# A change to a kernel

A Trainium2 kernel in raw Bass. Each change is traced through the code before it is run; then its result is given, and at the end why.

## The inputs

From the reference program:

~~~python
D_MODEL = 1024
BATCH = 1
SEQ = 256
DEPTH = 2
GRID_W = 64
CTX_LEN = 256
F_GROUPS = 4
F_GROUP_DIM = D_MODEL // 8
F_WIDTH = F_GROUPS * F_GROUP_DIM
HEAD_DIM = 64
N_HEADS = (D_MODEL // 2) // HEAD_DIM
N_KV_HEADS = N_HEADS // 4
GQ = N_HEADS // N_KV_HEADS
Q_WIDTH = N_HEADS * HEAD_DIM
KV_WIDTH = N_KV_HEADS * HEAD_DIM
KV_START = F_WIDTH + Q_WIDTH
MIX_IN = F_WIDTH + Q_WIDTH + 2 * KV_WIDTH
MIX_OUT = F_WIDTH + Q_WIDTH
Q_BLOCK = 128
ROPE_THETA = 10000.0
AXIS_ROT_DIM = HEAD_DIM // 2
ATTN_SCALE = HEAD_DIM ** -0.5
D_INNER = 2 * D_MODEL
SSM_HEAD_DIM = 64
N_SSM_HEADS = D_INNER // SSM_HEAD_DIM
N_GROUPS = 4
HEADS_PER_GROUP = N_SSM_HEADS // N_GROUPS
D_STATE = 128
D_CONV = 5
CONV_PAD = D_CONV // 2
CONV_DIM = D_INNER + 2 * N_GROUPS * D_STATE
SSM_IN = D_INNER + CONV_DIM + 2 * N_SSM_HEADS
CHUNK = 128
DT_MIN = 0.001
DT_MAX = 0.1
A_MIN = 1.0
A_MAX = 16.0
D_FF = 2816
N_EXPERTS = 8
TOP_K = 2
D_FF_EXPERT = 3584
N_EVEN = (DEPTH + 1) // 2
N_ODD = DEPTH // 2
~~~

The reference program's inputs, by name, type and shape:

~~~text
x: float32 [1, 256, 1024]
c: float32 [1, 1024]
ctx: float32 [1, 256, 1024]
c_ctx: float32 [1024]
ada_w: float32 [2, 1024, 6144]
ada_b: float32 [2, 6144]
norm_w: float32 [2, 4, 1024]
mix_in_w: float32 [1, 1024, 1280]
q_norm_w: float32 [1, 64]
k_norm_w: float32 [1, 64]
mix_out_w: float32 [1, 1024, 1024]
ffn_gu_w: float32 [1, 1024, 5632]
ffn_down_w: float32 [1, 2816, 1024]
ssm_in_w: float32 [1, 1024, 5184]
ssm_conv_w: float32 [1, 5, 3072]
ssm_conv_b: float32 [1, 3072]
ssm_dt_bias: float32 [1, 2, 32]
ssm_a_log: float32 [1, 2, 32]
ssm_d: float32 [1, 32]
ssm_norm_w: float32 [1, 2048]
ssm_out_w: float32 [1, 2048, 1024]
router_w: float32 [1, 1024, 8]
moe_gu_w: float32 [1, 8, 1024, 7168]
moe_down_w: float32 [1, 8, 3584, 1024]
~~~

## The kernel

This version passes the check below. Parts that the changes do not touch are left out, as marked.

~~~python
from contextlib import ExitStack
import numpy as np
import concourse.bass as bass
from concourse import mybir
P = 128
D_MODEL = 1024
SEQ = 256
CTX_LEN = 256
GRID_W = 64
F_GROUPS = 4
F_GROUP_DIM = D_MODEL // 8
F_WIDTH = F_GROUPS * F_GROUP_DIM
# ... lines 13 to 20 left out
N_GROUPS = 4
# ... lines 22 to 33 left out
UNIT = 2048
PIECE = 1024
RAW = 6
SPL = 4
# ... lines 38 to 53 left out
GROUP_UNITS = 5
# ... lines 55 to 57 left out
S_Z = S_FFN + 4 * FFN_STEPS
S_DT = S_Z + 2
S_GRP = S_DT + 1
S_SSMOUT = S_GRP + N_GROUPS * GROUP_UNITS - 2
S_MOE = S_SSMOUT + 2 * U_MIXOUT
# ... lines 63 to 113 left out
def build(nc, A, out):
    es = ExitStack()
    with es:
        def sb(name, shape, dt=F32):
            return es.enter_context(nc.sbuf_tensor(name, shape, dt))
        def sem(name):
            return es.enter_context(nc.semaphore(name))
        bank = [es.enter_context(nc.psum_tensor(f"bank{i}", [P, 512], F32)) for i in range(8)]
        raw = sb("raw", [P, RAW, UNIT])
        hi = sb("hi", [P, SPL, PIECE], F32R)
        lo = sb("lo", [P, SPL, PIECE], F32R)
# ... lines 125 to 212 left out
        def hcol(q):
            return raw[:, FFN_SLOTS + q // 4, (q % 4) * 512:(q % 4 + 1) * 512] if q < 16 else \
# ... lines 215 to 225 left out
        sx = Arena(0, raw[:, RAW // 2:, :].rearrange("p a b -> p (a b)"), RAW // 2 * UNIT)
# ... lines 227 to 263 left out
        lgc = o0.take(8)
        lg = v3(o0.take(16), 2)
        top = v3(o0.take(16), 2)
        idxf = v3(o0.take(16), 2)
        sel12 = o0.take(32).rearrange("p (b c n) -> p b c n", b=2, c=2)
        sel1, sel2 = sel12[:, :, 0, :], sel12[:, :, 1, :]
        comb = v3(o0.take(16), 2)
        mask = v3(o0.take(16), 2)
        posm = v3(o0.take(16), 2)
        posm2 = v3(o0.take(16), 2)
        gd, ge, gs, g1, g2 = (o0.take(2) for _ in range(5))
        most_f = o0.take(1)
        pick16 = v3(o0.take(128).bitcast(BF16), 2)
        tok_n = o0.take(1)
        tok16 = o0.take(2).bitcast(BF16)[:, 0:2]
        xg_rows = mptmp
        xn_rows = nc.dram_tensor("xn_rows", (SEQ, D_MODEL), F32, kind="Internal").ap()
        first_cap, row_of, pick = (v3(o0.take(16), 2) for _ in range(3))
        w1, w2, r1, r2 = (o0.take(2) for _ in range(4))
        row_idx = sb("row_idx", [P, 5], I32)
        from_tok = row_idx[:, 4:5]
        moe_rows = nc.dram_tensor("moe_rows", ((N_EXPERTS - 1) * P, D_MODEL), F32, kind="Internal").ap()
        idx8 = sb("idx8", [P, 2, 8], U32)
        cnt = sb("cnt", [P, 9], I32)
        raw_landed = [sem(f"raw_landed{i}") for i in range(RAW)]
        hi_ready, lo_ready, piece_used = sem("hi_ready"), sem("lo_ready"), sem("piece_used")
        m_hi, m_lo, m_used = sem("m_hi"), sem("m_lo"), sem("m_used")
        ada_used, ada_part, ada_col, ada_done = (sem(n) for n in ("ada_used", "ada_part", "ada_col", "ada_done"))
        wsum_landed = [sem(f"wsum_landed{i}") for i in range(2)]
        wsum_used = sem("wsum_used")
        ld_x, ld_ctx, ld_con, ld_first, ld_vec, ld_qkw, ld_ssm, ld_rw = (
            sem(n) for n in ("ld_x", "ld_ctx", "ld_con", "ld_first", "ld_vec", "ld_qkw", "ld_ssm", "ld_rw"))
        zeroed, vec_t, vec_cols, sc_ready = (
            sem(n) for n in ("zeroed", "vec_t", "vec_cols", "sc_ready"))
        mod_ready = sem("mod_ready")
        n_ss, n_rms, n_rstd, xn_ready, xt_done, xmod_done, xsplit_hi, xsplit_done = (
            sem(n) for n in ("n_ss", "n_rms", "n_rstd", "xn_ready", "xt_done", "xmod_done", "xsplit_hi", "xsplit_done"))
        lin_evac = sem("lin_evac")
        dft_t1, dft_t1s, dft_out, dft_hi, dft_lo = (sem(n) for n in ("dft_t1", "dft_t1s", "dft_out", "dft_hi", "dft_lo"))
        qk_v, qk_ss, qk_rms, qk_ready, qk_t, qk_tc = (
            sem(n) for n in ("qk_v", "qk_ss", "qk_rms", "qk_ready", "qk_t", "qk_tc"))
        at_s, at_m, at_mx, at_exp, at_r, at_nrm, at_t, at_pt, at_pv, at_oh, at_ol = (
            sem(n) for n in ("at_s", "at_m", "at_mx", "at_exp", "at_r", "at_nrm", "at_t", "at_pt", "at_pv", "at_oh", "at_ol"))
        grow_t, grow_ready = sem("grow_t"), sem("grow_ready")
        po_ss, po_rms, po_rstd, po_t, po_done = (sem(n) for n in ("po_ss", "po_rms", "po_rstd", "po_t", "po_done"))
# ... lines 309 to 315 stand in the diff
        pr_copy, cv_v, cv_acc, cv_out, tr_t, tr_copy, cb_t, cb_m = (
            sem(n) for n in ("pr_copy", "cv_v", "cv_acc", "cv_out", "tr_t", "tr_copy", "cb_t", "cb_m"))
        zs_done = sem("zs_done")
        xe_ready, st_t, st_v, st_done = (sem(n) for n in ("xe_ready", "st_t", "st_v", "st_done"))
        bc_t, ce_exp, sg_ready, mt_exp, mt_ready, ce_ready, yy_t = (
            sem(n) for n in ("bc_t", "ce_exp", "sg_ready", "mt_exp", "mt_ready", "ce_ready", "yy_t"))
        gy_v, gy_done, gq_done, gn_t, gn_copy, gn_rms, gn_rstd, gf_v, gf_hi, gf_done = (
            sem(n) for n in ("gy_v", "gy_done", "gq_done", "gn_t", "gn_copy", "gn_rms", "gn_rstd", "gf_v", "gf_hi", "gf_done"))
        lg_t, rt_v, rt_e, rt_t, rt_done = (sem(n) for n in ("lg_t", "rt_v", "rt_e", "rt_t", "rt_done"))
        slot_ready, gat_t, gat_mod, gat_hi, gat_lo, gs_ready, gs_t, gT_ready, cmb_t, cmb_add = (
            sem(n) for n in ("slot_ready", "gat_t", "gat_mod", "gat_hi", "gat_lo", "gs_ready", "gs_t", "gT_ready", "cmb_t", "cmb_add"))
        rw_scaled, lg_const, rt_cnt = (sem(n) for n in ("rw_scaled", "lg_const", "rt_cnt"))
        so_half, o_sq, o_ev, ph_t, x_half = (sem(n) for n in ("so_half", "o_sq", "o_ev", "ph_t", "x_half"))
        e_sq = sem("e_sq")
        rx_t, rx_act, rx_dve = (sem(n) for n in ("rx_t", "rx_act", "rx_dve"))
        stored, first_added = sem("stored"), sem("first_added")
        rows_out, row_ready, rows_in = sem("rows_out"), sem("row_ready"), sem("rows_in")
        idx_t, fetch_ready, xrows_moved = (sem(n) for n in ("idx_t", "fetch_ready", "xrows_moved"))
        vstep, astep = sem("vstep"), sem("astep")
        ssg = [st1, st2, ssg2, sc[:, :, :].rearrange("p k n -> p (k n)")]
        def unit_of_split(s):
            return 2 * ADA_FIRST + s if s < S_MIXOUT else s + 2 * N_RAW_ADA + U_MIXIN % 2
        def unit_of_ada(a):
            return 2 * a if a < ADA_FIRST else 2 * a + U_MIXIN + U_MIXIN % 2
        U_MOE = unit_of_split(S_MOE)
        def wcols(w, c0, n):
            return w.rearrange("(t p) n -> p t n", p=P)[:, :, c0:c0 + n]
        def slot(u):
            ffn_u, first_u, end_u = (unit_of_split(s) for s in (S_FFN, S_Z, S_SSMOUT))
            if u < ffn_u:
                return u % RAW
            if u < first_u:
                return (u - ffn_u) % FFN_SLOTS
            if u < end_u + RAW:
                return (u - first_u) % (RAW // 2)
            return (u - end_u - RAW // 2) % RAW
        def raw_ada(a):
            s = slot(unit_of_ada(a))
            return raw[:, s:s + 2, :].rearrange("p s n -> p (s n)").rearrange("p (t n) -> p t n", t=KC)
        def rawv(u, t):
            return raw[:, slot(u), :].rearrange("p (t n) -> p t n", t=t)
        order_moe = moe_order(MOE_STEPS)
        def pos_of(order):
            return {k: i for i, k in enumerate(order)}
        pos_moe = pos_of(order_moe)
# ... lines 361 to 407 left out
            return (0, 1) if a - N_ADA // 2 < ADA_FIRST else (0,)
        def pair_of(j):
            return ITERS[2 * j:2 * j + 2] if 0 <= j < N_PAIRS else []
        NQ = 8
        NST, NEV = 6, 4
        ST_BLOCKS = ((2, 3, 0), (3, 2, 1))
        CONV_X, CONV_B, CONV_C = range(4), 4, 5
        def unit_heads(g, q):
            d, hp = divmod(q, 4)
            return d, hp, d * N_SSM_HEADS + g * HPG + 2 * hp
        def state_of(d, b):
            return hst[d][b if d == 0 else 1 - b]
        ssd_order = []
        for g in range(N_GROUPS + 1):
            if g < N_GROUPS:
                ssd_order += [("x", g, 0), ("x", g, 1), ("bc", g, 0)]
            if g >= 2:
                ssd_order += [("z", g - 1, 0), ("z", g - 1, 1)]
        ssd_at = {key: n for n, key in enumerate(ssd_order)}
        assert len(ssd_order) == S_SSMOUT - S_GRP
        def conv_unit(g, i):
            return ssd_at[("x", g, i // 2) if i < 4 else ("bc", g, 0)]
        SLOTS = 10
        def used_by(g, k):
            if g < 0:
                return 2 * S_GRP + min(k, 6)
            if g == 0:
                return 2 * S_GRP + 6 + min(k, 6)
            a = 2 * S_GRP + 12 + 10 * (g - 1)
            if g < N_GROUPS - 1:
                return a + k
            return a + min(k, 4) + max(0, k - 6)
        LIN_MIXOUT = U_MIXIN * NBLK
        LIN_SSMOUT = LIN_MIXOUT + 2 * NBLK
        P_MIXOUT, N_MIXOUT = 2 * S_MIXOUT, 4 * U_MIXOUT
        RT_N = 1
        def is_pair_unit(s):
            return S_GRP <= s < S_SSMOUT and ssd_order[s - S_GRP][0] == "bc"
        signals = {unit_of_ada(a): 16 for a in range(N_RAW_ADA)}
        signals.update({unit_of_split(s): 32 if is_pair_unit(s) else 16 for s in range(S_MOE)})
        landed, total = {}, [0] * RAW
        for u in sorted(signals):
            total[slot(u)] += signals[u]
            landed[u] = total[slot(u)]
        PER_SLOT = 16 * (MOE_UNITS // RAW)
# ... lines 453 to 460 stand in the diff
        J_SLOTS, J_GATHER = 3, 5
        C_MOE, Y_MOE = FFN_CHUNKS, 8
        def wait_from(eng, s, n):
            if not isinstance(n, int) or n > 0:
                eng.wait_ge(s, n)
        def ffn_bank(j, i):
            return bank[4 * (j % 2) + i]
        block = es.enter_context(nc.Block())
        @block.sync
        def _(sp):
            owner = {}
            def free(u):
                if slot(u) in owner:
                    kind, n = owner[slot(u)]
                    if kind == "ada":
                        sp.wait_ge(ada_used, n + 1)
                    else:
                        sp.wait_ge(lo_ready, 2 * (n + 1))
            def load(u, kind, n, dst, src):
                free(u)
                sp.dma_start(dst, src).then_inc(raw_landed[slot(u)], 16)
                owner[slot(u)] = (kind, n)
            def load_ada(a0, a1):
                for a in range(a0, a1):
                    l, c = divmod(a, N_ADA // 2)
                    u = unit_of_ada(a)
                    free(u + 1)
                    load(u, "ada", a, raw_ada(a), wcols(A["ada_w"][l], c * ACOL, ACOL))
                    owner[slot(u + 1)] = ("ada", a)
            def load_cols(s, w, c0, n=UCOL):
                u = unit_of_split(s)
                load(u, "split", s, rawv(u, 8)[:, :, 0:n], wcols(w, c0, n))
            load_ada(0, 2)
            sp.dma_start(xres[:, :, :], A["x"].rearrange("o (b p) n -> p (o b) n", p=P)).then_inc(ld_x, 16)
            load_ada(2, ADA_FIRST)
            for i in range(U_MIXIN):
                load_cols(S_MIXIN + i, A["mix_in_w"][0], i * UCOL)
                if i == 0:
                    sp.dma_start(xctx, A["ctx"].rearrange("o (b p) n -> p (o b) n", p=P)).then_inc(ld_ctx, 16)
            sp.dma_start(first, A["first"]).then_inc(ld_first, 16)
            sp.dma_start(qkw[:, 0, :], A["q_norm_w"][0].partition_broadcast(P)).then_inc(ld_qkw, 16)
            sp.dma_start(qkw[:, 1, :], A["k_norm_w"][0].partition_broadcast(P)).then_inc(ld_qkw, 16)
            load_ada(ADA_FIRST, N_RAW_ADA)
            for i in range(2 * U_MIXOUT):
                half, kh = divmod(i % U_MIXOUT, 2)
                u = unit_of_split(S_MIXOUT + i)
# ... lines 507 to 529 left out
            for i in range(2 * FFN_STEPS):
                s = S_FFN + 2 * FFN_STEPS + i
                u, r = unit_of_split(s), i % FFN_STEPS * UCOL
# ... lines 533 to 538 left out
            load_cols(S_DT, w_in, D_INNER + CONV_DIM, 2 * N_SSM_HEADS)
            for n, (kind, g, i) in enumerate(ssd_order):
                s = S_GRP + n
                if kind == "bc":
                    u = unit_of_split(s)
                    load(u, "split", s, rawv(u, 8)[:, :, 0:P], wcols(w_in, b0 + g * P, P))
                    sp.dma_start(rawv(u, 8)[:, :, P:2 * P], wcols(w_in, c0 + g * P, P)).then_inc(raw_landed[slot(u)], 16)
# ... lines 546 to 553 left out
            for i in range(2 * U_MIXOUT):
# ... lines 555 to 559 left out
                u = unit_of_split(S_SSMOUT + i)
                load(u, "split", S_SSMOUT + i, rawv(u, 4),
# ... lines 562 to 564 left out
            def expert_weights(e, it, first, keep=False):
                gu = A["moe_gu_w"][0][bass.ds(e, 1)].rearrange("o k n -> (o k) n")
                dn = A["moe_down_w"][0][bass.ds(e, 1)].rearrange("o k n -> (o k) n")
                for i, (k, j, h) in enumerate(order_moe):
                    u = U_MOE + i
                    if keep and i == 2 * RAW:
                        sp.wait_ge(y_evac, Y_MOE + 2 * it)
                        sp.dma_start(moe_rows.rearrange("(e p) n -> e p n", p=P)[bass.ds(e - 1, 1)].rearrange("o p n -> (o p) n"),
                                     yexp).then_inc(rows_out, 16)
                    if first and i < RAW:
                        sp.wait_ge(lo_ready, 2 * (S_MOE + i - RAW + 1))
                    else:
                        sp.wait_ge(m_lo, it * MOE_PIECES + 2 * (i - RAW + 1))
                    if k == "d":
                        r = j * MCOL + h * (MCOL // 2)
                        sp.dma_start(rawv(u, 2), dn[r:r + MCOL // 2, :].rearrange("(t p) n -> p t n", p=P)
                                     ).then_inc(raw_landed[slot(u)], 16)
                    else:
                        c = j * MCOL + (D_FF_EXPERT if k == "u" else 0)
                        sp.dma_start(rawv(u, 4), wcols(gu[h * 4 * P:(h + 1) * 4 * P, :], c, MCOL)
                                     ).then_inc(raw_landed[slot(u)], 16)
            expert_weights(0, 0, True)
            with sp.Fori(1, N_EXPERTS) as e:
                expert_weights(e, e, False, True)
            sp.wait_ge(rt_done, RT_N)
            most = sp.value_load(cnt[0:1, 8:9], min_val=0, max_val=2 * P)
            with sp.If(most > CAP):
                with sp.Fori(0, N_EXPERTS) as e:
                    n = sp.value_load(cnt[0:1, bass.ds(e, 1)], min_val=0, max_val=2 * P)
                    with sp.If(n > CAP):
                        expert_weights(e, e + N_EXPERTS, False)
                    with sp.Else():
                        for k in range(RAW):
                            s = raw_landed[slot(U_MOE + k)]
                            sp.wait_ge(s, landed_moe(k, e + N_EXPERTS) - 16)
                            sp.sem_inc(s, PER_SLOT)
            rows = out.rearrange("o (b p) n -> p (o b) n", p=P)
            sp.wait_ge(first_added, 1)
            sp.dma_start(rows[:, 0, :], xres[:, 0, :]).then_inc(stored, 16)
            for half in range(2):
                o = slice(half * 512, (half + 1) * 512)
                sp.wait_ge(po_done, 11 + half)
                sp.dma_start(rows[:, 1, o], xres[:, 1, o]).then_inc(stored, 16)
            sp.wait_ge(stored, 48)
        @block.gpsimd
# ... lines 610 to 635 stand in the diff
                    pool.tensor_tensor(dst.rearrange("p (h q) -> p h q", h=HPG),
                                       xtok[g % 2][:, blk, :].rearrange("p (h q) -> p h q", h=HPG),
                                       scale[:, blk, a:a + HPG].unsqueeze(2).to_broadcast((P, HPG, 64)),
                                       ALU.mult).then_inc(done, 1)
                def xE_(k):
                    d, j = divmod(k, 3)
                    n = g * NST + k
                    if n >= 2:
                        pool.wait_ge(st_t, n - 1)
                    scaled_x(xE[k % 2], ST_BLOCKS[d][j], eE, d, xe_ready)
                def ce_(q):
                    pool.wait_ge(ce_exp, g * NQ + q + 1)
                    pool.tensor_tensor(v3(ce[q % 2], 2), v3(ce[q % 2], 2),
# ... lines 649 to 680 stand in the diff
            for n in range(1, N_EXPERTS):
                pool.wait_ge(fetch_ready, n + 2)
                pool.wait_ge(gat_t, 2 * n)
                pool.indirect_dma_start(out=xg_rows, out_offset=None, in_=xn_rows,
                                        in_offset=bass.IndirectOffsetOnAxis(ap=from_tok, axis=0)
                                        ).then_inc(xrows_moved, 16)
            pool.wait_ge(po_done, 10)
            pool.wait_ge(row_ready, 1)
            pool.wait_ge(rows_out, 16 * (N_EXPERTS - 1))
            for i, t in enumerate((yout, rows2)):
                for b in range(2):
                    pool.indirect_dma_start(out=t[:, b, :], out_offset=None, in_=moe_rows,
                                            in_offset=bass.IndirectOffsetOnAxis(ap=row_idx[:, 2 * i + b:2 * i + b + 1], axis=0)
                                            ).then_inc(rows_in, 16)
            pool.wait_ge(po_t, 9)
            pool.tensor_tensor(xres[:, 0, :], xres[:, 0, :], mptmp, ALU.add).then_inc(first_added, 1)
        @block.tensor
        def _(pe):
            mm = pe.matmul
            def tok3(o, a_hi, a_lo, w_hi, w_lo, first, last, group=True):
                kw = {} if group else {"skip_group_check": True}
                mm(o, a_hi, w_hi, start=first, stop=False, **kw)
                mm(o, a_hi, w_lo, start=False, stop=False, **kw)
                return mm(o, a_lo, w_hi, start=False, stop=last, **kw)
            def fill(o, n):
                for _ in range(n):
                    mm(o, ident, con[:, 0:256], start=True, stop=True)
            def wpart(p, t, n, off=0, width=None):
                a = t * n + off
                return hi[:, p % SPL, a:a + (width or n)], lo[:, p % SPL, a:a + (width or n)]
            pe.wait_ge(ld_vec, 16 * 7)
            pe.wait_ge(ld_con, 16)
            for t, n, c in ((vb, 96, 0), (va, 120, 1), (vc, 120, 2)):
                pe.transpose(bank[5 + c][:, 0:n], t[0:n, :], ident[0:n, 0:n]).then_inc(vec_t, 1)
            def ada_a(a):
                u = unit_of_ada(a)
                pe.wait_ge(raw_landed[slot(u)], landed[u])
                if a == 0:
                    pe.wait_ge(sc_ready, 2)
                if a > 0:
                    pe.wait_ge(ada_part, a)
                w = raw_ada(a)
                for k in range(KC):
                    for g in range(4):
                        m = mm(bank[6][32 * g:32 * g + 32, 0:P], sc[:, k, :], w[:, k, g * P:(g + 1) * P],
# ... lines 726 to 751 left out
            def mix_in(u, h, blocks):
# ... lines 753 to 769 left out
                if blocks[-1] == NBLK - 1:
                    m.then_inc(piece_used, 1)
# ... lines 772 to 888 left out
            def mix_out(i):
# ... lines 890 to 901 left out
                m.then_inc(piece_used, 1)
# ... lines 903 to 920 left out
            def up(j, kind, n0, n1):
                for h in range(2):
# ... lines 923 to 934 left out
                    if n1 == 4 * P:
                        m.then_inc(piece_used, 1)
            def down(q):
# ... lines 938 to 948 left out
                m.then_inc(piece_used, 1)
# ... lines 950 to 973 left out
            def z_first(i, h):
# ... lines 975 to 983 left out
                m.then_inc(piece_used, 1)
# ... lines 985 to 991 left out
            for blocks, n in ((LAT, 10), (CTX, 12)):
# ... lines 993 to 995 left out
                for h in range(2):
                    p = 2 * S_DT + h
# ... lines 998 to 1003 left out
                    if blocks is CTX:
                        m.then_inc(piece_used, 1)
# ... lines 1006 to 1009 left out
            def proj(kind, g, i, h):
                n = ssd_at[(kind, g, i)]
                p = 2 * (S_GRP + n) + h
# ... lines 1013 to 1028 left out
                m.then_inc(piece_used, 1)
# ... lines 1030 to 1112 left out
            def ssm_out(i, h, blocks=LAT):
                kq, half = SSM_OUT[i]
                p = 2 * (S_SSMOUT + i) + h
# ... lines 1116 to 1123 left out
                if blocks[-1] == LAT[-1]:
                    m.then_inc(piece_used, 1)
# ... lines 1126 to 1240 left out
            def mpiece(p, a):
                return hi[:, p % SPL, a:a + 512], lo[:, p % SPL, a:a + 512]
# ... lines 1243 to 1325 left out
                        turn_rows(it + 1)
                moe_swiglu(it, at_step)
            gather(0)
            expert(0, None, True)
            with pe.Fori(1, N_EXPERTS - 1) as e:
                expert(e, None, True)
            expert(N_EXPERTS - 1, 0, False)
            for b in range(2):
                combine(N_EXPERTS - 1, 0, b)
            pe.wait_ge(rt_done, RT_N)
            most = pe.value_load(cnt[0:1, 8:9], min_val=0, max_val=2 * P)
            with pe.If(most > CAP):
                with pe.Fori(0, N_EXPERTS) as e:
                    n = pe.value_load(cnt[0:1, bass.ds(e, 1)], min_val=0, max_val=2 * P)
                    with pe.If(n > CAP):
                        gather(e + N_EXPERTS)
                        expert(e + N_EXPERTS, e + 1, False)
                        for b in range(2):
                            combine(e + N_EXPERTS, e + 1, b)
                    with pe.Else():
                        it = e + N_EXPERTS
                        for s, before, per in ((m_used, it * MOE_PIECES, MOE_PIECES),
                                               (ht_t, it * MOE_STEPS, MOE_STEPS),
                                               (gat_t, 2 * it, 2), (gs_t, e + 1, 1), (cmb_t, 4 * (e + 1), 4)):
                            pe.wait_ge(s, before)
                            pe.sem_inc(s, per)
        @block.scalar
        def _(act):
            A_ = act.activation
            spl = [SPL]
            act.dma_start(vb[0:64, :], A["norm_w"].rearrange("i n (k q) -> (i n k) q", q=P)).then_inc(ld_vec, 16)
            act.dma_start(vb[64:80, :], A["ssm_norm_w"].rearrange("i (k q) -> (i k) q", q=P)).then_inc(ld_vec, 16)
            act.dma_start(vb[80:88, :], A["c"].rearrange("i (k q) -> (i k) q", q=P)).then_inc(ld_vec, 16)
            act.dma_start(vb[88:96, :], A["c_ctx"].rearrange("(k q) -> k q", q=P)).then_inc(ld_vec, 16)
            act.dma_start(con[:, :], A["const"]).then_inc(ld_con, 16)
            act.dma_start(va[0:96, :], A["ada_b"].rearrange("l (c q) -> (l c) q", q=P)).then_inc(ld_vec, 16)
            act.dma_start(va[96:120, :], A["ssm_conv_b"].rearrange("l (c q) -> (l c) q", q=P)).then_inc(ld_vec, 16)
            act.dma_start(vc[0:120, :], A["ssm_conv_w"].rearrange("l t (c q) -> (l t c) q", q=P)).then_inc(ld_vec, 16)
            def hi_piece(p):
                u = unit_of_split(p // 2)
                if p % 2 == 0:
                    act.wait_ge(raw_landed[slot(u)], landed[u])
                if p >= SPL:
                    act.wait_ge(piece_used, p - SPL + 1)
                A_(hi[:, p % SPL, :], raw[:, slot(u), (p % 2) * PIECE:(p % 2 + 1) * PIECE], ACT.Copy
# ... lines 1371 to 1378 stand in the diff
                if p % 2 == 0:
                    act.wait_ge(raw_landed[u], landed_moe(p // 2, it))
                if first and p < SPL:
                    act.wait_ge(piece_used, P_MOE - SPL + p + 1)
                else:
                    act.wait_ge(m_used, it * MOE_PIECES + p - SPL + 1)
                A_(hi[:, p % SPL, :], raw[:, u, (p % 2) * PIECE:(p % 2 + 1) * PIECE], ACT.Copy).then_inc(m_hi, 1)
            steps = [0]
            def own(ins):
                ins.then_inc(astep, 1)
                steps[0] += 1
                act.wait_ge(astep, steps[0])
            act.wait_ge(vec_cols, 3)
            act.wait_ge(zeroed, 1)
            A_(sc[:, :, 0], cols[:, V_C:V_C + KC], ACT.Silu).then_inc(sc_ready, 1)
            A_(sc[:, :, 1], cols[:, V_CC:V_CC + KC], ACT.Silu).then_inc(sc_ready, 1)
            def ada_copy(a, o=bank[6], p_=part):
                act.wait_ge(ada_used, a + 1)
                if a > 0:
                    act.wait_ge(ada_col, a)
                A_(p_, o[:, 0:P], ACT.Copy).then_inc(ada_part, 1)
            def norm_a(n):
                if n < 4:
                    act.wait_ge(*((ld_x, 16) if n < 2 else (ld_ctx, 16)))
                else:
                    act.wait_ge(po_done, n - 3)
                if n >= 2:
                    act.wait_ge(xt_done, n - 1)
                if n == 0:
                    act.wait_ge(zeroed, 2)
                A_(xn_of(n), xblk[NORMS[n][2]], ACT.Square, accum_out=ss[:, n:n + 1]).then_inc(n_ss, 1)
                act.wait_ge(n_ss, n + 1)
                A_(rms[:, n:n + 1], ss[:, n:n + 1], ACT.Sqrt, scale=1.0 / D_MODEL, bias=epsc[:, 0:1]).then_inc(n_rms, 1)
            def norm_b(n):
                m, s, b = NORMS[n]
                act.wait_ge(xt_done, n + 1)
                act.wait_ge(mod_ready, (2, 5, 9)[m])
                if n >= 2:
                    act.wait_ge(xsplit_done, norms(n - 1))
                a_, b_ = mod_cols(m, s)
                for k in range(KC):
                    i = A_(t32_of(n)[:, k * P:(k + 1) * P], norm_bank(n, k),
                           ACT.Identity, scale=a_[:, k:k + 1], bias=b_[:, k:k + 1])
                i.then_inc(xmod_done, 1)
            def norm_b_half(n, h):
# ... lines 1424 to 1447 left out
            def lin_in():
                for u in range(U_MIXIN):
                    hi_to(min(2 * u + 2 + SPL, 2 * S_MIXOUT))
                    act.wait_ge(piece_used, 2 * u + 2)
# ... lines 1452 to 1507 left out
            hi_to(2 * S_MIXOUT + SPL)
# ... lines 1509 to 1513 left out
            def mix_evac(ps, half):
                act.wait_ge(piece_used, P_MIXOUT + 8 * ps + 4 * half + 4)
# ... lines 1516 to 1518 left out
            for i in range(N_MIXOUT):
                hi_to(P_MIXOUT + i + 1 + SPL)
# ... lines 1521 to 1544 left out
            norm_a(7)
            def h_hi(q):
                act.wait_ge(h_done, q % FFN_CHUNKS + 1)
                if q >= 4:
                    act.wait_ge(piece_used, P_DOWN + q - 3)
                n0 = q // FFN_CHUNKS * 2 * P
                A_(fth[:, q % 4, :], hcol(q % FFN_CHUNKS)[:, n0:n0 + 2 * P], ACT.Copy).then_inc(f_hi, 1)
            def y_out(ps):
                act.wait_ge(piece_used, P_DOWN + (ps + 1) * FFN_CHUNKS)
                for half in range(2):
                    A_(y[:, 2 * ps, half * 512:(half + 1) * 512], bank[4 * (1 - ps) + half][:, :], ACT.Copy).then_inc(y_evac, 1)
            norm_b(6)
            norm_b(7)
            for j in range(FFN_STEPS):
                p = P_UP + 4 * j
                hi_to(p + 1 + SPL)
                hi_to(p + 2 + SPL)
                act.wait_ge(piece_used, p + 2)
                for c in range(2):
                    if j >= 1:
                        act.wait_ge(h_done, 2 * j - 1 + c)
                    A_(sg[c], ffn_bank(j, c)[:, :], ACT.Silu).then_inc(sil_done, 1)
                hi_to(p + 3 + SPL)
                hi_to(p + 4 + SPL)
                if j == FFN_STEPS - 3:
                    for q in range(4):
                        h_hi(q)
            for q in range(2 * FFN_CHUNKS):
                hi_to(min(P_DOWN + q + 1 + SPL, 2 * S_DT - 1))
                if q + 4 < 2 * FFN_CHUNKS:
                    h_hi(q + 4)
                n = q - FFN_CHUNKS
                if n == -1:
                    y_out(0)
                if n in (1, 2):
                    act.wait_ge(y_evac, 4)
                    post_a(n + 3)
                if n in (4, 5):
                    norm_a(n + 4)
                if n in (11, 12):
                    norm_b(n - 3)
            y_out(1)
            hi_to(2 * S_DT)
            act.wait_ge(y_evac, 8)
            post_a(6)
            post_a(7)
            norm_a(10)
# ... lines 1592 to 1597 stand in the diff
            act.wait_ge(ld_ssm, 48)
            A_(arow, arow, ACT.Exp).then_inc(dt_e, 1)
            act.wait_ge(dt_v, 2)
            A_(st2, st2, ACT.Exp, scale=-1.0).then_inc(dt_e, 1)
            def conv_in(g, i):
                n, u = 6 * g + i, conv_unit(g, i)
                if i % 2 == 0:
                    act.wait_ge(pr_first, u + 1)
                else:
                    act.wait_ge(piece_used, 2 * (S_GRP + u) + 2)
                if n == 0:
                    act.wait_ge(zeroed, 4)
                if n >= 2:
                    act.wait_ge(cv_acc, n - 1)
                    act.wait_ge(cv_out, n - 1)
                ns = 1 if i == CONV_C else 2
                ch = (4 * g, 4 * g + 1, 4 * g + 2, 4 * g + 3, 16 + g, 20 + g)[i]
                a = V_CONVW + (D_CONV // 2) * 24 + ch
                src = bank[i % 2][:, 0:ns * SEQ]
                A_(cacc[n % 2][:, 0:ns * SEQ], src, ACT.Identity, scale=cols[:, a:a + 1],
                   bias=cols[:, V_CONVB + ch:V_CONVB + ch + 1])
                A_(cpad[n % 2][:, 0:ns, 2:2 + SEQ], v3(src, ns), ACT.Copy).then_inc(pr_copy, 1)
            def conv_out(g, i):
                n = 6 * g + i
                act.wait_ge(cv_acc, n + 1)
                if i == CONV_B and g > 0:
                    act.wait_ge(cb_t, g)
                src = cacc[n % 2] if i != CONV_C else cacc[n % 2][:, 0:SEQ]
                if i < 4:
                    src = v3(src, 2)
                dst = bT if i == CONV_B else cT[g % 2] if i == CONV_C else xs[:, g % 2::2 - g % 2, i, :]
                A_(dst, src, ACT.Silu).then_inc(cv_out, 1)
            def tok(g, i):
                act.wait_ge(tr_t, 5 * g + i + 1)
                dst = btok[g % 2][:, :, :] if i == CONV_B else xtok[g % 2][:, :, i * P:(i + 1) * P]
                A_(dst, v3(bank[5 - i % 2][:, :], NBLK), ACT.Copy).then_inc(tr_copy, 1)
            def zs(g, i):
                u = ssd_at[("z", g, i)]
                for c in range(2):
                    if c == 0:
                        act.wait_ge(pr_first, u + 1)
                    else:
                        act.wait_ge(piece_used, 2 * (S_GRP + u) + 2)
                    A_(gy[:, 4 * g + 2 * i + c, :], bank[c][:, 0:SEQ], ACT.Copy).then_inc(pr_copy, 1)
                if i == 1 and g < N_GROUPS - 1:
# ... lines 1643 to 1654 left out
            def zs_first():
                act.wait_ge(piece_used, 2 * S_DT)
# ... lines 1657 to 1661 left out
            def project(g, k):
                hi_to(used_by(g - 1, k) + SPL)
                if g == 0 and k == 2:
                    zs_first()
                if g == N_GROUPS:
                    if k in (1, 3):
                        zs(g - 1, k // 2)
                    if k == 4:
                        act.wait_ge(piece_used, 2 * S_SSMOUT)
# ... lines 1671 to 1738 left out
            hi_to(2 * S_SSMOUT + 4 + SPL)
# ... lines 1740 to 1742 left out
            hi_to(2 * S_SSMOUT + 7 + SPL)
            late(N_GROUPS - 1, 3)
            norm_rms(3, 4)
            hi_to(2 * S_SSMOUT + 9 + SPL)
            norm_hi(3)
            hi_to(2 * S_SSMOUT + 10 + SPL)
# ... lines 1749 to 1751 left out
            hi_to(P_MOE)
            def out_square(b, half):
                if b == 0:
                    act.wait_ge(so_half, half + 1)
                else:
                    act.wait_ge(piece_used, P_MOE - 2 * (1 - half))
# ... lines 1758 to 1834 left out
            most = act.value_load(cnt[0:1, 8:9], min_val=0, max_val=2 * P)
            with act.Fori(1, N_EXPERTS - 1) as e:
                expert(e, None, True)
            expert(N_EXPERTS - 1, 0, False)
            A_(rms[:, 31:32], epsc[:, :], ACT.Sqrt)
            def end_square(i, count):
                b, half = divmod(i, 2)
                act.wait_ge(cmb_add, count)
                A_((mt32, mt32b)[b][:, half * 512:(half + 1) * 512], yout[:, b, half * 512:(half + 1) * 512], ACT.Square,
                   accum_out=ss[:, 26 + i:27 + i]).then_inc(e_sq, 1)
            def end_rms(n):
                act.wait_ge(po_ss, n + 1)
                A_(rms[:, 14 + n:15 + n], ss[:, 14 + n:15 + n], ACT.Sqrt, scale=1.0 / D_MODEL, bias=epsc[:, 0:1]
                   ).then_inc(po_rms, 1)
            def end(added):
                for b in range(2):
                    for half in range(2):
                        end_square(2 * b + half, added(2 * b + half))
                    end_rms(10 + b)
            with act.If(most < CAP + 1):
                end(lambda i: i + 2)
            with act.Else():
                with act.Fori(0, N_EXPERTS) as e:
                    n = act.value_load(cnt[0:1, bass.ds(e, 1)], min_val=0, max_val=2 * P)
                    with act.If(n > CAP):
                        for i in range(SPL):
                            hi_moe(i, e + N_EXPERTS)
                        gather_mod(e + N_EXPERTS)
                        expert(e + N_EXPERTS, e + 1, False)
                    with act.Else():
                        it = e + N_EXPERTS
                        for s, before, per in ((m_hi, it * MOE_PIECES, MOE_PIECES),
                                               (sil_done, C_MOE + it * MOE_STEPS, MOE_STEPS),
                                               (ht_hi, it * MOE_STEPS, MOE_STEPS),
                                               (gat_mod, 2 * it, 2), (gT_ready, e + 1, 1), (y_evac, Y_MOE + 2 * it, 1)):
                            act.wait_ge(s, before)
                            act.sem_inc(s, per)
                end(lambda i: 4 * (N_EXPERTS + 1) + 1)
        @block.vector
        def _(dve):
            TT, TS, STT = dve.tensor_tensor, dve.tensor_scalar, dve.scalar_tensor_tensor
            spl = [0]
            def lo_sub(p, u, h, done):
                TT(lo[:, p % SPL, :], raw[:, u, h * PIECE:(h + 1) * PIECE], hi[:, p % SPL, :].bitcast(F32), ALU.subtract
                   ).then_inc(done, 1)
# ... lines 1880 to 1890 stand in the diff
                dve.wait_ge(m_hi, it * MOE_PIECES + p + 1)
                lo_sub(p, slot(U_MOE + p // 2), p % 2, m_lo)
            steps = [0]
            def own(ins):
                ins.then_inc(vstep, 1)
                steps[0] += 1
                dve.wait_ge(vstep, steps[0])
            for i, (n, c) in enumerate(((96, V_NORM), (120, V_ADAB), (120, V_CONVW))):
                dve.wait_ge(vec_t, i + 1)
                dve.tensor_copy(cols[:, c:c + n], bank[5 + i][:, 0:n]).then_inc(vec_cols, 1)
            def ada_take(a, o=bank[7]):
                l, c = divmod(a, N_ADA // 2)
                dve.wait_ge(ada_col, a + 1)
                TT(ada[:, l, 4 * c:4 * c + 4, :], v3(o[:, 0:8], 4),
                   cols[:, V_ADAB + l * 48 + 4 * c:V_ADAB + l * 48 + 4 * c + 4].unsqueeze(2).to_broadcast((P, 4, 2)),
                   ALU.add).then_inc(ada_done, 1)
            def norm_w(l, i):
                a = V_NORM + (l * 4 + i) * KC
                return cols[:, a:a + KC].unsqueeze(2).to_broadcast((P, KC, 2))
            def scale_cols(m):
                l, w = divmod(m, 2)
                STT(moda[:, m, :, :], ada[:, l, 24 * w + KC:24 * w + 2 * KC, :], 1.0, norm_w(l, 2 * w),
                    ALU.add, ALU.mult).then_inc(mod_ready, 1)
            def scale_half(h):
                k = slice(4 * h, 4 * h + 4)
                STT(moda[:, 0, k, :], ada[:, 0, KC + 4 * h:KC + 4 * h + 4, :], 1.0, norm_w(0, 0)[:, k, :],
                    ALU.add, ALU.mult).then_inc(mod_ready, 1)
            def gate_cols(m):
                l, w = divmod(m, 2)
                TT(gatec[:, m, :, :], ada[:, l, 24 * w + 2 * KC:24 * w + 3 * KC, :], norm_w(l, 2 * w + 1), ALU.mult
                   ).then_inc(mod_ready, 1)
            def norm_a(n):
                dve.wait_ge(n_rms, n + 1)
                dve.reciprocal(rstd[:, n:n + 1], rms[:, n:n + 1]).then_inc(n_rstd, 1)
                dve.wait_ge(n_rstd, n + 1)
                TS(xn_of(n), xblk[NORMS[n][2]], rstd[:, n:n + 1], None, ALU.mult).then_inc(xn_ready, 1)
            def norm_b(n):
                b = NORMS[n][2]
                dve.wait_ge(xmod_done, norms(n + 1))
                dve.tensor_copy(xh[:, :, b * P:(b + 1) * P], v3(t32_of(n), KC)).then_inc(xsplit_hi, 1)
                dve.wait_ge(xsplit_hi, norms(n + 1))
                TT(xl[:, :, b * P:(b + 1) * P], v3(t32_of(n), KC), xh[:, :, b * P:(b + 1) * P].bitcast(F32), ALU.subtract
                   ).then_inc(xsplit_done, 1)
            def norm_b_half(n, h):
                k, o = slice(4 * h, 4 * h + 4), slice(n * P, (n + 1) * P)
# ... lines 1936 to 2086 left out
            def y_out(ps):
                dve.wait_ge(piece_used, P_DOWN + (ps + 1) * FFN_CHUNKS)
# ... lines 2089 to 2120 left out
            for j in range(FFN_STEPS):
# ... lines 2122 to 2127 left out
                dve.wait_ge(piece_used, p + 4)
# ... lines 2129 to 2135 left out
            for q in range(2 * FFN_CHUNKS):
                lo_to(min(P_DOWN + q + 1 + SPL, 2 * S_DT - 1))
# ... lines 2138 to 2161 left out
            lo_to(2 * S_DT)
# ... lines 2163 to 2166 left out
            lo_to(2 * S_GRP)
            norm_b(10)
            norm_b(11)
            lo_to(2 * S_GRP + SPL)
# ... lines 2171 to 2307 left out
            lo_to(2 * S_SSMOUT + 3 + SPL)
            gated(N_GROUPS - 1)
            lo_to(2 * S_SSMOUT + 4 + SPL)
            norm_ab(2)
            norm_lo(2)
            lo_to(2 * S_SSMOUT + 7 + SPL)
            norm_ab(3)
            lo_to(2 * S_SSMOUT + 9 + SPL)
# ... lines 2316 to 2528 left out
~~~

## The check

Each version is built for the chip and then run in the instruction-level simulator with its race detector on. The run must end, and the outputs must be finite and agree with the reference within bounds. A version can fail by a data race, a semaphore race, a deadlock, NaN or inf, wrong values, a read of memory that it has not written, or a refusal by the build. The simulator fills memory that was never written with NaN and refuses most reads of bytes that still belong to an earlier tile. The race detector takes semaphore waits and drains, with what follows from them, as order. Queue order serves between TensorE's matmuls and transposes, except in the row-tile case below; on another engine it does not order a compute instruction's write after an earlier compute instruction's read, whatever the distance. It also counts as data races, when nothing orders them, two engines on one PSUM bank and 32-partition quadrant, reads included; two matmuls from different row tiles of one tiling mode into one bank and quadrant; and two Pool instructions in which different Q7 cores both read or both write the same 16 partitions, the cores being counted from each operand's start partition. A wait on an engine's compute instruction covers its earlier compute instructions. Most reads of SBUF or PSUM bytes last written under another tensor's name are refused, padding included.

## Change 1, to the kernel above

~~~diff
--- before.py
+++ after.py
@@ -309,7 +309,7 @@
         sil_done, h_done, ht_t, ht_hi, ht_lo, y_evac = (
             sem(n) for n in ("sil_done", "h_done", "ht_t", "ht_hi", "ht_lo", "y_evac"))
         f_hi, f_lo = sem("f_hi"), sem("f_lo")
-        g_hi, first_hi = sem("g_hi"), sem("first_hi")
+        first_hi = sem("first_hi")
         dt_rows, dt_cols = sem("dt_rows"), sem("dt_cols")
         dt_v, dt_e, dt_a, dt_t, dt_x = (sem(n) for n in ("dt_v", "dt_e", "dt_a", "dt_t", "dt_x"))
         pr_first = sem("pr_first")
@@ -453,8 +453,7 @@
         def landed_moe(i, it):
             return total[slot(U_MOE + i)] + 16 * (i // RAW + 1) + it * PER_SLOT
         P_MOE = 2 * S_MOE
-        P_POOL, P_SSMOUT = 2 * S_DT, 2 * S_SSMOUT
-        N_POOL = P_SSMOUT - P_POOL
+        P_SSMOUT = 2 * S_SSMOUT
         def z_bank(i, c):
             return bank[(6, 4)[i] + c][:, SEQ:2 * SEQ]
         P_UP, P_DOWN = 2 * S_FFN, 2 * S_FFN + 4 * FFN_STEPS
@@ -610,26 +609,14 @@
         def _(pool):
             pool.memset(sc[:, :, :], 0.0).then_inc(zeroed, 1)
             pool.memset(epsc[:, :], EPS).then_inc(zeroed, 1)
-            def hi_grp(r):
-                p = P_POOL + r
-                u = unit_of_split(p // 2)
-                if p % 2 == 0:
-                    pool.wait_ge(raw_landed[slot(u)], landed[u])
-                pool.wait_ge(piece_used, p - SPL + 1)
-                pool.tensor_copy(hi[:, p % SPL, :], raw[:, slot(u), (p % 2) * PIECE:(p % 2 + 1) * PIECE]
-                                 ).then_inc(g_hi, 1)
             for p in range(SPL):
                 u = unit_of_split(p // 2)
                 if p % 2 == 0:
                     pool.wait_ge(raw_landed[slot(u)], landed[u])
                 pool.tensor_copy(hi[:, p, :], raw[:, slot(u), (p % 2) * PIECE:(p % 2 + 1) * PIECE]).then_inc(first_hi, 1)
-            for r in range(SPL):
-                hi_grp(r)
             pool.wait_ge(xsplit_done, norms(N_SSM + 4))
             for t in cpad:
                 pool.memset(t, 0.0).then_inc(zeroed, 1)
-            for r in range(SPL, 8 + SPL):
-                hi_grp(r)
             for g in range(N_GROUPS):
                 def scaled_x(dst, blk, scale, d, done):
                     a = d * N_SSM_HEADS + g * HPG
@@ -649,32 +636,20 @@
                                        cT[g % 2].unsqueeze(1).to_broadcast((P, 2, 2 * P)), ALU.mult).then_inc(ce_ready, 1)
                 pool.wait_ge(dt_x, 3)
                 pool.wait_ge(tr_copy, 5 * g + 4)
-                def ahead(k):
-                    r = 8 + SPL + (k if g == 0 else 6 + 10 * (g - 1) + k)
-                    if r < N_POOL and (g > 0 or k < 6):
-                        hi_grp(r)
                 xE_(0)
                 xE_(1)
-                ahead(0)
                 xE_(2)
                 pool.wait_ge(cv_out, 6 * (g + 1))
                 ce_(0)
                 ce_(1)
-                ahead(1)
                 xE_(3)
                 xE_(4)
                 ce_(2)
-                ahead(2)
                 xE_(5)
                 ce_(3)
-                ahead(3)
                 ce_(4)
-                ahead(4)
                 for q in range(5, NQ):
                     ce_(q)
-                    ahead(q)
-                ahead(8)
-                ahead(9)
             pool.wait_ge(fetch_ready, 2)
             pool.dma_start(xn_rows.rearrange("(b p) n -> p b n", p=P), rows2[:, :, :]).then_inc(xrows_moved, 16)
             pool.wait_ge(xrows_moved, 16)
@@ -1371,8 +1346,7 @@
                    ).then_inc(hi_ready, 1)
             def hi_to(n):
                 while spl[0] < min(n, P_MOE):
-                    if not P_POOL <= spl[0] < P_SSMOUT:
-                        hi_piece(spl[0])
+                    hi_piece(spl[0])
                     spl[0] += 1
             def hi_moe(p, it, first=False):
                 u = slot(U_MOE + p // 2)
@@ -1592,6 +1566,7 @@
             norm_a(11)
             norm_b(10)
             norm_b(11)
+            hi_to(2 * S_GRP)
             act.wait_ge(piece_used, 2 * S_DT + 2)
             for i in range(2):
                 A_(dtr[:, i * 2 * P:(i + 1) * 2 * P], bank[4 + i][0:64, 0:2 * P], ACT.Copy).then_inc(dt_rows, 1)
@@ -1880,11 +1855,7 @@
             def lo_to(n):
                 while spl[0] < min(n, P_MOE):
                     p = spl[0]
-                    if P_POOL <= p < P_SSMOUT:
-                        dve.wait_ge(g_hi, p - P_POOL + 1)
-                    else:
-                        dve.wait_ge(*((first_hi, p + 1) if p < SPL else
-                                      (hi_ready, p + 1 - SPL - (N_POOL if p >= P_SSMOUT else 0))))
+                    dve.wait_ge(*((first_hi, p + 1) if p < SPL else (hi_ready, p + 1 - SPL)))
                     lo_sub(p, slot(unit_of_split(p // 2)), p % 2, lo_ready)
                     spl[0] += 1
             def lo_moe(p, it):
~~~

### Trace

1. Hunks in order.
 - Semaphores: `g_hi` is dropped; `first_hi` stays.
 - Constants: `P_POOL` and `N_POOL` go; `P_SSMOUT` stays.
 - Pool block: `hi_grp` and its calls for r = 0..3 and 4..11 go. The `first_hi` copies and the `cpad` memsets stay.
 - Pool group loop: `ahead` and its calls go.
 - ACT `hi_to`: the skip of pieces 2*S_DT .. 2*S_SSMOUT-1 goes, so `hi_piece` makes them (`hi`, `raw_landed`, `piece_used`, `hi_ready`).
 - ACT: `hi_to(2 * S_GRP)` is added after `norm_b(11)`.
 - DVE `lo_to`: it waits `first_hi` for p < SPL, else `hi_ready` at p + 1 - SPL.

2. Names. Remaining readers of `g_hi`, `P_POOL` and `N_POOL`: the printed ones were in `hi_grp`, `ahead`, `hi_to` and `lo_to`, all edited. Left-out lines might use one, but nothing printed does. `P_SSMOUT` is kept. No new buffer appears, so space does not grow.

3. Numbering of `hi_ready`. Does the new wait value match? ACT starts at `spl = [SPL]`, so piece 4 is the first increment and piece p gives value p - 3 = p + 1 - SPL. Pool's four first pieces count on `first_hi` 1..4. Formerly pieces past the range subtracted `N_POOL`; now ACT issues those 2*S_SSMOUT - 2*S_DT increments itself. With S_SSMOUT = S_GRP + 4*5 - 2 and S_GRP = S_DT + 1, that is 2 + 36 = 38 pieces. The count matches on the first piece, in the middle and past the end.

4. Waits that left with Pool. `hi_grp` waited `raw_landed[slot(u)]` on even p and `piece_used` at p - SPL + 1. `hi_piece` has both: `act.wait_ge(raw_landed[slot(u)], landed[u])` and `act.wait_ge(piece_used, p - SPL + 1)`. Overwriting `hi[:, p % SPL, :]` therefore remains ordered after the matmuls of piece p - 4. The ACT copy from SBUF fp32 `raw` to SBUF `hi` has the same form as the neighbouring pieces, so operands are legal.

5. Does anything else on Pool rely on removed waits? `pool.memset(t, 0.0)` on `cpad` keeps `pool.wait_ge(xsplit_done, norms(N_SSM + 4))`. `xE_` keeps `dt_x`, `tr_copy` and `st_t`; `ce_` keeps `ce_exp`. Some of these were additionally delayed by `piece_used` waits in `ahead`. Whether a Pool write leaned on those turns on left-out lines; it is not needed for what follows.

6. First ACT trip in the new range. `hi_to(2 * S_DT)` leaves spl at 2*S_DT. ACT then does `post_a(6)`, `post_a(7)`, norms 10 and 11, and the added `hi_to(2 * S_GRP)`. Since S_GRP = S_DT + 1, this makes exactly two pieces, 2*S_DT and 2*S_DT+1. They need `piece_used` 2*S_DT-3 and 2*S_DT-2, met while PE is still in the `z_first` pieces. DVE's `lo_to(2 * S_GRP)` takes these two before its own `norm_b(10)`.

7. Could that already be a cycle: ACT `norm_b(11)` against DVE `lo_to(2 * S_GRP)`? ACT's `norm_b(11)` waits `xsplit_done` at norms(10), which is DVE's `norm_b(9)`, not its `norm_b(10)`. It also waits `xt_done` 12, from PE transposes whose place is in left-out lines. On the printed lines there is no cycle here; ACT reaches the added call and DVE proceeds to `norm_b(10)`, `norm_b(11)`.

8. The next DVE line is `lo_to(2 * S_GRP + SPL)`, directly after `norm_b(11)`. It handles p = 2*S_GRP .. 2*S_GRP+3 and waits `hi_ready` 2*S_GRP-3 for the first of them. Formerly that piece came from Pool's `hi_grp(2)` on its own queue, needing only `raw_landed` and `piece_used` 2*S_DT+1. Who makes it now? ACT, in its program order.

9. ACT after the added call: `act.wait_ge(piece_used, 2 * S_DT + 2)`, two copies into `dtr` with `dt_rows`, `act.wait_ge(ld_ssm, 48)`, the Exp of `arow`, then `act.wait_ge(dt_v, 2)` and the Exp of `st2`. These lines are contiguous with no `hi_to` between. The next printed `hi_to` is in `project`, whose g = 0, k = 0 call targets `used_by(-1, 0) + SPL` = 2*S_GRP + 4. Its definition, and so any call, follows the `dt_v` wait. Hence piece 2*S_GRP cannot get its `hi` before `dt_v` reaches 2.

10. Who raises `dt_v`? The increments are in left-out lines. Pool's code, almost wholly printed, has none. The wait guards `A_(st2, st2, ACT.Exp, scale=-1.0)`, which takes the dt data; those come through `dtr`, copied only after `piece_used` 2*S_DT+2. That value is raised under `if blocks is CTX`, with the pair `(CTX, 12)` indicating all twelve norms split, so after DVE's `norm_b(11)`. A DVE operation on that data must therefore stand after `norm_b(11)`, and the line directly after it is `lo_to(2 * S_GRP + SPL)`. The name follows the `_v` pattern of Vector steps (`cv_v`), with `dt_e` as ACT's counterpart.

11. Following it through: DVE stands at `hi_ready` >= 2*S_GRP-3 while ACT has given 2*S_GRP-4 (last piece 2*S_GRP-1). ACT stands at `dt_v` >= 2, which DVE raises later in its queue. The Trainium skill's PSUM page calls the VectorE and ScalarE queues strict FIFO, so neither can step over its wait. Pool waits at `dt_x`, and PE wants `lo` of piece 2*S_GRP. Nothing else supplies `hi_ready`.

12. Later trips, briefly. `project(0, 1)` would need `piece_used` 2*S_GRP+1, and `project(2, k)` starts at 2*S_GRP+12; these targets trail PE by SPL pieces and look consistent with `conv_in`'s own `piece_used` waits. The last `hi_to(2 * S_SSMOUT + ...)` numbering closes by step 3. None of this is reached.

13. Weighing. Numbering, buffer reuse and operands hold. The cycle of steps 8 to 11 is met on every schedule, because it lies in program order of two queues. The one unseen link is that DVE raises `dt_v`, and the data path supports it. The forecast is a deadlock at the start of the SSM groups.

Verdict before the run: it deadlocks (chance of passing: 10 in 100).

### Result

The version deadlocked.

~~~text
DeadlockException: Deadlock detected!
simulate(): machine quiescent with 10 timeline(s) still parked — deadlock:
  Core 0: DVE waits for ACT, ACT waits for DVE.
  The program has branches, so an instruction said to be still to come may never run.
  Core 0: DVE is stuck at I-15235 (TensorTensor, kernel.py:1853): hi_ready (Sem106) is 116 and must be >= 117. ACT I-11600 (Activation, kernel.py:1345) would add 1, but comes 2 instructions after I-11597, where ACT is stuck; 51 more instructions would add to it.
  Core 0: ACT is stuck at I-11597 (Activation, kernel.py:1576): dt_v (Sem181) is 0 and must be >= 2. DVE I-15244 (TensorTensor, kernel.py:2144) would add 1, but comes 5 instructions after I-15235, where DVE is stuck; 4 more instructions would add to it.
  Core 0: PL is stuck at I-1180 (EventSemaphore, just before kernel.py:623): dt_x (Sem185) is 0 and must be >= 3. DVE I-15282 (TensorTensor, kernel.py:2166) would add 1, but comes 26 instructions after I-15235, where DVE is stuck; 2 more instructions would add to it.
  Core 0: SP is stuck at I-266 (DMACopy, kernel.py:480): lo_ready (Sem107) is 120 and must be >= 122. DVE I-15235 (TensorTensor, kernel.py:1853) would add 1, but DVE is st
~~~

## Trying a fix

Step 11 found it: DVE wants `hi_ready` 117 and has 116, so 2*S_GRP is 120; ACT is held at `dt_v` >= 2, whose DVE increment comes 5 instructions later. ACT must supply all SPL pieces of `lo_to(2 * S_GRP + SPL)`, 120 to 123, before that wait.

~~~diff
--- before.py
+++ after.py
@@ -1567,5 +1567,5 @@
             norm_b(10)
             norm_b(11)
-            hi_to(2 * S_GRP)
+            hi_to(2 * S_GRP + SPL)
             act.wait_ge(piece_used, 2 * S_DT + 2)
             for i in range(2):
~~~

Pieces 120 to 123 need `piece_used` 117 to 120. The last value is 2*S_DT + 2, which ACT awaited on the next line anyway. Loads of units 60 and 61 need `lo_ready` 116 and 118, already reached. DVE can then pass to the `dt_v` work. The later `project` calls keep their targets, and `used_by` sums to 36 pieces. The risk is a hidden cycle between them and left-out DVE or PE lines. Chance of passing: 83 in 100.

The patched version passed the check.

The run confirms that making the four pieces before the `dt_v` wait breaks the cycle; nothing was run on a chip. The "units 60 and 61" of the try are the split indices S_GRP and S_GRP + 1; their unit numbers are what `unit_of_split` gives for them. The `lo_ready` counts are right, since `load_cols` and `load` take the split index for them. The patch cures the fault and keeps the change. It gives up a possible overlap: the `dtr` copies now stand behind the copies of pieces 120 to 123. By the printed lines a separate call for pieces 120 to 123 could also stand between those copies and `act.wait_ge(dt_v, 2)`, with `hi_to(2 * S_GRP)` kept before the `piece_used` wait; that was not run. The forecast's feared hidden cycle did not show.

## Why change 1 failed

The deciding rule, from the Trainium skill's PSUM page, is that ScalarE and VectorE queues are strict FIFO: neither engine can step over its wait to reach the increment that the other needs. Before the change Pool made these pieces with `hi_grp`, on its own queue, and DVE waited `g_hi`, so ACT's stop at `dt_v` held back no `hi` piece. A chip would hang too (not run).

The trace in hindsight. The forecast was right, by the right cause. Steps 8 to 11 decided it.

Step 8 is false in "`piece_used` 2*S_DT+1": `hi_grp(2)` has p = 2*S_DT + 2, so p - SPL + 1 is 2*S_DT - 1. The verdict does not use it. Step 12 has the direction reversed in "trail PE by SPL pieces": the `hi_to` targets in `project` are `used_by(g - 1, k) + SPL`, SPL pieces ahead of the used count. Its "starts at 2*S_GRP+12" is the value of `used_by(1, 0)`; the target of `project(2, 0)` is 2*S_GRP + 16. The verdict does not use these either; the pass of the patched version shows that the later targets close.

Step 10 inferred from data flow and name that DVE raises `dt_v`; those lines were left out, and the message confirms it. Step 11's PE claim also rests on left-out lines, and the printed part of the message does not settle it; its Pool wait on `dt_x` is confirmed. Step 7's opening is settled: ACT passed `norm_b(11)`. Step 5's doubt about Pool's lost waits was not settled by the failing run, but the patched version lacks the same waits and passed the check.

To carry over. When work moves from one engine's queue to another's, check for each consumer wait that the new producer issues that item before any wait of its own that only a later step of the consumer can meet; matching totals are not enough. Here the look-ahead of `lo_to(2 * S_GRP + SPL)` had to be matched by ACT before `dt_v`.
